# A change to a kernel

A Trainium2 kernel in Tile for eight cores. Each change is traced through the code before it is run; then its result is given, and at the end why.

## The inputs

From the reference program:

~~~python
D_MODEL = 1024
BATCH = 1
SEQ = 1024
DEPTH = 2
N_AB_LAYERS = (DEPTH + 1) // 2
N_C_LAYERS = DEPTH // 2
RG_WIDTH = D_MODEL
RG_BLOCKS = 8
RG_BLOCK_DIM = RG_WIDTH // RG_BLOCKS
RG_CONV = 4
RG_C = 8.0
HG_WIDTH = D_MODEL
HG_HEAD_DIM = 128
HG_HEADS = HG_WIDTH // HG_HEAD_DIM
HG_CHUNK = 64
AB_IN_WIDTH = 2 * RG_WIDTH + 4 * HG_WIDTH
AB_MIX_WIDTH = RG_WIDTH + HG_WIDTH
AB_SPLITS = [RG_WIDTH, 2 * RG_WIDTH, 2 * RG_WIDTH + HG_WIDTH,
             2 * RG_WIDTH + 2 * HG_WIDTH, 2 * RG_WIDTH + 3 * HG_WIDTH]
RW_WIDTH = 2 * D_MODEL
RW_HEAD_DIM = 64
RW_HEADS = RW_WIDTH // RW_HEAD_DIM
RW_LORA = 64
RMS_EPS = 1e-6
GN_EPS = 64e-5
kernel_name = "hybrid_rglru_hgrn2_rwkv7_trunk"
_first_inputs = setup_float32
_narrow_inputs = setup_float32
~~~

The reference program's inputs, by name, type and shape, before any split over the cores:

~~~text
x: bfloat16 [1, 1024, 1024]
ab_norm_g: bfloat16 [1, 1024]
ab_w_in: bfloat16 [1, 1024, 6144]
rg_conv_w: bfloat16 [1, 4, 1024]
rg_conv_b: bfloat16 [1, 1024]
rg_w_a: bfloat16 [1, 8, 128, 128]
rg_b_a: bfloat16 [1, 1024]
rg_w_x: bfloat16 [1, 8, 128, 128]
rg_b_x: bfloat16 [1, 1024]
rg_lambda: bfloat16 [1, 1024]
hg_lb_logits: bfloat16 [2, 1024]
hg_norm_g: bfloat16 [1, 128]
ab_w_out: bfloat16 [1, 2048, 1024]
c_norm_g: bfloat16 [1, 1024]
c_mu: bfloat16 [1, 6, 1024]
c_w_r: bfloat16 [1, 1024, 2048]
c_w_k: bfloat16 [1, 1024, 2048]
c_w_v: bfloat16 [1, 1024, 2048]
c_w_g: bfloat16 [1, 1024, 2048]
c_w0: bfloat16 [1, 2048]
c_w1: bfloat16 [1, 1024, 64]
c_w2: bfloat16 [1, 64, 2048]
c_a0: bfloat16 [1, 2048]
c_a1: bfloat16 [1, 1024, 64]
c_a2: bfloat16 [1, 64, 2048]
c_k_k: bfloat16 [1, 2048]
c_k_a: bfloat16 [1, 2048]
c_r_k: bfloat16 [1, 32, 64]
c_lnx_g: bfloat16 [1, 2048]
c_lnx_b: bfloat16 [1, 2048]
c_w_o: bfloat16 [1, 2048, 1024]
final_g: bfloat16 [1024]
~~~

## The kernel

This version passes the check below. Parts that the changes do not touch are left out, as marked.

~~~python
import math
from contextlib import ExitStack
from concourse import bass, mybir
from concourse import masks as cmasks
BF = mybir.dt.bfloat16
F32 = mybir.dt.float32
AF = mybir.ActivationFunctionType
OP = mybir.AluOpType
G8 = [list(range(8))]
AX = ("core_a", "core_b", "hbm")
W = 130
NEG = -math.exp(-0.5)
# ... lines 13 to 56 left out
def flat_rows(ap, n):
    nd = len(ap.shape)
    f = ap[tuple(slice(None) for _ in range(nd))].flatten()
    return f.rearrange("(r f) -> r f", r=n)
def kernel(tc, ins, outs):
    nc = tc.nc
# ... lines 63 to 69 stand in the diff
        kw = {}
        if bias is not None:
            kw["bias"] = bias
        if accum_out is not None:
            kw["accum_out"] = accum_out
        S.activation(out, in_, func, scale=scale, **kw)
    def ln_exp():
        S.preload_act_table_set("natural_log_exp_and_others")
    def exp_tanh():
        S.preload_act_table_set("exp_and_others")
    def flat(x):
        return x.rearrange("p a b -> p (a b)")
    def blk(x):
        return x.rearrange("p (c t) -> p c t", c=8)
    def blk4(x):
        return x.rearrange("p (c t) -> p c t", c=4)
    def a2a(out, in_, pattern, after=None):
        with tc.collective(replica_groups=G8, shared_outs=[out], sems=1) as cc:
            (recv,) = cc.sems
            inc = cc.remote_dma_broadcast_einops(out, in_, remote_sem=recv, **pattern)
            if after is not None:
                after()
            cc.wait_inc(recv, inc, acquire=[out])
    AG = dict(repeat="R p a f -> S p a R f")
    H = [slice(0, 512), slice(512, 1024)]
    HB = [slice(0, 4), slice(4, 8)]
    st_all = ExitStack()
    with st_all:
# ... lines 98 to 104 left out
        ident = cp.tile([128, 128], BF, name="ident")
        prowA = cp.tile([128, 128], BF, name="prowA")
        prowB = cp.tile([128, 128], BF, name="prowB")
        eps = cp.tile([128, 6], F32, name="eps")
        wrk = [wp.tile([128, 8, 256], BF, name=f"wrk{i}") for i in range(3)]
        wrk.append(wg_.tile([128, 8, 256], BF, name="wrk3"))
# ... lines 111 to 113 left out
        wout = wop.tile([128, 16, 1024], BF, name="wout")
        xown = hp.tile([128, 1024], BF, name="xown")
        xh = hp.tile([8, 1024], BF, name="xh")
        esel = hp.tile([8, W], BF, name="esel")
        ish = hp.tile([128, W], BF, name="ish")
        yg = hp.tile([128, 2, 8, W], BF, name="yg")
        DM = hp.tile([128, 48, 128], BF, name="DM")
        hT = rp.tile([128, 8, W], BF, name="hT")
# ... lines 122 to 127 left out
        ones = cp.tile([128, 128], BF, name="ones")
# ... lines 129 to 133 left out
        PC = {}
        npar = [0, 0]
        for s_, lst in enumerate((PA, PB)):
# ... lines 137 to 140 left out
        def col(name, i=0, n=1):
            s_, o = PC[name]
            return pcols[s_][:, o + i : o + i + n]
        def diag(out, cols, n):
            P.affine_select(
                out=out,
                in_=cols.unsqueeze(2).broadcast_to([128, n, 128]),
                compare_op=OP.is_equal,
                fill=0.0,
                base=0,
# ... lines 151 to 157 stand in the diff
            xnT = lw.tile([128, 8, 8, 128], BF, name="xnT")
            def ldw(j):
                nc.sync.dma_start(
# ... lines 161 to 167 left out
            ):
# ... lines 169 to 174 left out
                P.memset(prowA[:], 0.0)
                for i, v in enumerate((1e-6, 64e-5, 1.0, 1e-18, -math.log(2.0), 0.0)):
                    P.memset(eps[:, i : i + 1], v)
# ... lines 178 to 184 stand in the diff
                nc.sync.dma_start(out=wab[:, 1, :], in_=ins["rg_w_x"][0, 0])
                P.memset(prowB[:], 0.0)
                P.memset(esrc[:], 0.0)
# ... lines 188 to 232 left out
                P.memset(obd[:], 0.0)
                P.memset(obd[0:64, 0:64], 1.0)
                P.memset(obd[64:128, 64:128], 1.0)
# ... lines 236 to 244 stand in the diff
                    return pp.tile(shape or [128, 512], dt, name="pp")
                pa_t = pt([128, 128], BF)
                T.transpose(pa_t[:], prowA[:], ident[:])
# ... lines 248 to 250 left out
                sc = lp.tile([128, 16], F32, name="sc")
# ... lines 252 to 268 left out
                def proj(j, n):
                    ps = pt()
                    for k in range(8):
                        mm(ps[:], win[j][:, k, :], flat(xnT[:, k])[:, H[n]], start=(k == 0), stop=(k == 7))
                    return ps
                thf = lp.tile([128, 1024], F32, name="thf")
                for n in range(2):
                    ps = proj(3, n)
                    act(thf[:, H[n]], ps[:], AF.Tanh, scale=0.5)
                lf = lp.tile([128, 1024], F32, name="lf")
                ln_exp()
# ... lines 280 to 297 stand in the diff
                    for j in range(4):
                        mm(ps[:], dg[:, j, :], xa[:, 1 + j + 512 * n : 1 + j + 512 * n + 512], start=(j == 0), stop=(j == 3))
# ... lines 300 to 316 stand in the diff
                    ps = pt()
                    mm(ps[:], wab[:, 0, :], xc[:, H[n]])
                    act(thr[:, H[n]], ps[:], AF.Tanh, bias=sc[:, 11:12], scale=0.5)
# ... lines 320 to 368 stand in the diff
                    for t4 in range(4):
                        tb = tb4 * 4 + t4
# ... lines 371 to 384 stand in the diff
                        cc = c4 * 4 + c
                        if cc < 7:
                            mm(ps[:, c, :], ken[:, cc, :], vn[:, cc, :])
                    for c in range(4):
# ... lines 389 to 410 stand in the diff
        xi = {i: hq.tile([128, 8, 128], BF, name=f"xi{i}") for i in (2, 1, 4, 0, 3)}
        xi[5] = xig
        vstk, tstk = ExitStack(), ExitStack()
        XV = {}
        with tc.psum_pool(name="ph", bufs=1) as ph, tc.manual_schedule(engines=CORE3):
            V.scalar_tensor_tensor(cbd[:], obd[:], -1.0 / 64, ident[:], OP.mult, OP.add)
            for p in range(2):
                V.tensor_scalar(hc[:, p : p + 1], col("c_w0", p), 0.5, None, OP.mult)
                V.tensor_scalar(hc[:, 2 + p : 3 + p], col("c_a0", p), 0.5, None, OP.mult)
                V.tensor_scalar(hc[:, 4 + p : 5 + p], col("c_k_a", p), 0.5, None, OP.mult)
# ... lines 421 to 454 stand in the diff
                    ps = ph.tile([128, 4, 128], F32, name="lerp", bufs=3)
                    for d4 in range(4):
# ... lines 457 to 466 left out
            XV[2] = vpb.tile([128, 8, 8, 128], BF, name="xv2")
            a2a(XV[2][:], xi[2][:], AG)
            lerp(1)
# ... lines 470 to 475 stand in the diff
            S.copy(lo[64:128, :], sps[64:128, 128:256])
            a2a(lT[:], lo[:], dict(repeat="R p f -> S p R f"))
            for i in (0, 3, 5):
                lerp(i)
# ... lines 480 to 487 stand in the diff
        XV[5] = vgp.tile([128, 8, 8, 128], BF, name="xv5")
        a2a(XV[5][:], xi[5][:], AG)
        el = st_all.enter_context(tc.sbuf_pool(name="el", bufs=1, side="right", reuse_waits="tile"))
        AR = [el.tile([128, 8, 2, 128], BF, name=f"AR{p}") for p in range(2)]
        NB = [el.tile([128, 8, 128], BF, name=f"NB{p}") for p in range(2)]
        KI = [el.tile([128, 8, 128], BF, name=f"KI{p}") for p in range(2)]
        gate = el.tile([128, 2, 1024], BF, name="gate")
# ... lines 495 to 501 stand in the diff
        def proj2(ps, wi, p, xv, n):
            for k in range(8):
                mm(ps[:], wrk[wi][:, k, p * 128 : p * 128 + 128], flat(xv[:, k])[:, H[n]], start=(k == 0), stop=(k == 7))
        def pt2():
            return pp.tile([128, 512], F32, name="pp2")
# ... lines 507 to 514 left out
        def ssq(item):
            (n_, p_), ksq_ = item
            ps2 = pt2()
# ... lines 518 to 539 left out
        for p in range(2):
            for n in range(2):
                ps = pt2()
                mm(ps[:], lora2[64:128, p * 128 : p * 128 + 128], lTf[64:128, H[n]])
# ... lines 544 to 550 stand in the diff
            cn = tpb.tile([128, 8, 129], F32, name="cn", tag="thcn", bufs=2)
            V.tensor_tensor(cn[:, :, 0:128], cb, mid.broadcast_to([128, 8, 128]), OP.subtract)
# ... lines 553 to 558 left out
        for n, p in order:
            rl = tpb.tile([128, 512], F32, name="rl", bufs=2)
# ... lines 561 to 582 stand in the diff
            V.tensor_tensor(AR[p][:, HB[n], 1, :], blk4(ps[:]), Wp[p][:, HB[n], 1:129], OP.mult)
            act(rk[:, p, H[n]], ps[:], AF.Copy, scale=col("c_r_k", p))
        def vpart(ps, c):
            for j in range(2):
                for k in range(8):
                    mm(ps[:, j, :], XV[3][:, k, c + j, :], wrk[2][:, k, :], start=(j == 0 and k == 0), stop=(k == 7))
            for j in range(2):
                S.copy(VP[:, c + j, :, 0:3:2, :], ps[:, j, :].rearrange("p (a h v) -> p a h v", a=2, h=2))
        for n in range(2):
# ... lines 592 to 598 stand in the diff
        tstk.close()
        wo2 = st_all.enter_context(tc.sbuf_pool(name="wo2", bufs=1, side="right"))
        oT = wo2.tile([128, 2, 8, 128], BF, name="oT")
        yT = wo2.tile([128, 2, 1024], BF, name="yT")
        NPQ = 3
        PQ = [wo2.tile([128, 2, 2, 2, 128], BF, name=f"PQ{i}") for i in range(NPQ)]
        for i in range(NPQ):
            P.memset(PQ[i][:], 0.0)
        St = wo2.tile([128, 2, 2, 128], BF, name="St")
        P.memset(St[:, 0], 0.0)
        late = {}
        def load_late():
# ... lines 611 to 623 left out
        with (
# ... lines 625 to 627 left out
            tc.manual_schedule(engines=CORE3),
        ):
# ... lines 630 to 635 stand in the diff
                return VP[:, c, p, h : h + 2, :].rearrange("p a b -> p (a b)")
            def pre(c):
                b = B[c]
                def s12(h, which):
                    def f():
                        key = "M1" if which == 0 else "M2"
                        if key not in b:
                            b[key] = ck.tile([128, 2, 2, 256], BF, name=key, bufs=4)
                        src = NB if which == 0 else KI
# ... lines 645 to 651 stand in the diff
                        if "X" not in b:
                            b["X"] = ck.tile([128, 2, 2, 128], BF, name="X", bufs=4)
                        s = psp.tile([128, 2, 128], F32, name="ps")
# ... lines 655 to 660 stand in the diff
                    for p in range(2):
                        P.tensor_scalar(b["dg"][:, p, :], ident[:], GG[p][:, c : c + 1], None, OP.mult)
                    b["BK"] = ck.tile([128, 2, 2, 128], BF, name="BK", bufs=4)
                    s = psp.tile([128, 2, 2, 128], F32, name="ps")
# ... lines 665 to 673 stand in the diff
                b["R"] = R
                for p in range(2):
                    mm(R[:, p, :, 0:64], AR[p][:, c, 0, :], ident[:], start=(p == 0), stop=False)
                for p in range(2):
# ... lines 678 to 688 stand in the diff
                    nT = psp.tile([128, 2, 2, 128], F32, name="ps")
                    for p in range(2):
# ... lines 691 to 716 stand in the diff
                    pq_ = b["PQ"]
                    z = psp.tile([128, 2, 128], F32, name="ps")
                    for p in range(2):
                        mm(z[:, p, :], ident[:], AR[p][:, c, 1, :], start=True, stop=False)
# ... lines 721 to 727 stand in the diff
                    for p in range(2):
                        mm(mt[:, p, :], ident[:], b["dg"][:, p, :], start=True, stop=False)
# ... lines 730 to 736 stand in the diff
                    if c < 7:
                        sn = psp.tile([128, 2, 128], F32, name="ps")
                        for p in range(2):
                            for h in range(2):
                                mm(sn[:, p, hs(h)], b["BK"][:, p, 1, :], VP[:, c, p, 2 * h, :], start=(h == 0), stop=False)
# ... lines 742 to 778 stand in the diff
                def fa():
                    yc = psp.tile([128, 2, 256], F32, name="ps")
                    for p in range(2):
                        mm(yc[:, p, :], cbd[:], yT[:, p, sl], start=(p == 0))
                    y2 = ck.tile([128, 512], BF, name="y2", bufs=2)
# ... lines 784 to 789 stand in the diff
                    mm(vs[:], obd[:], d_["y2"][:])
# ... lines 791 to 834 stand in the diff
        with (
            tc.psum_pool(name="po", bufs=1) as po,
            tc.sbuf_pool(name="fin", bufs=1) as fp,
            tc.manual_schedule(engines=CORE3),
        ):
# ... lines 840 to 851 left out
            f1 = fp.tile([128, 1], F32, name="f1")
            V.tensor_tensor(f1[:], fs[:, 0:1], fs[:, 1:2], OP.add)
            f2 = fp.tile([128, 1], F32, name="f2")
# ... lines 855 to 861 left out
~~~

## The check

Each version is built for the chip and then run in the instruction-level simulator with its race detector on. The run must end, and the outputs must be finite and agree with the reference within bounds. A version can fail by a data race, a semaphore race, a deadlock, NaN or inf, wrong values, a read of memory that it has not written, or a refusal by the build. The simulator fills memory that was never written with NaN and refuses most reads of bytes that still belong to an earlier tile. Tile gives a tile its slot at its first write; tiles of one tag take their slots in the order in which the code first writes them, while other ready work may be reordered; a deadlock over slots is found when the kernel is built.

## Change 1, to the kernel above

~~~diff
--- before.py
+++ after.py
@@ -63,7 +63,7 @@
     V, S, P, T = nc.vector, nc.scalar, nc.gpsimd, nc.tensor
     pid = nc.partition_id()
     E = mybir.EngineType
-    CORE3 = {E.Activation, E.DVE, E.PE}
+    CORE3 = {E.Activation, E.DVE, E.PE, E.Pool}
     def mm(out, lhsT, rhs, start=True, stop=True):
         T.matmul(out, lhsT, rhs, start=start, stop=stop, skip_group_check=True)
     def act(out, in_, func, bias=None, scale=1.0, accum_out=None):
@@ -151,7 +151,8 @@
                 pattern=[[0, n], [-1, 128]],
                 channel_multiplier=1,
             )
-        lwstk = ExitStack()
+        lwstk, hpstk = ExitStack(), ExitStack()
+        hph = hpstk.enter_context(tc.psum_pool(name="hph", bufs=1))
         with lwstk:
             lw = lwstk.enter_context(tc.sbuf_pool(name="l1w", bufs=1))
             win = [lw.tile([128, 8, 128], BF, name=f"win{j}") for j in range(6)]
@@ -178,7 +179,7 @@
                 ln_exp()
                 for name, n in PA:
                     o = PC[name][1]
-                    S.dma_start(out=prowA[o : o + n, :], in_=flat_rows(ins[name], n))
+                    P.dma_start(out=prowA[o : o + n, :], in_=flat_rows(ins[name], n))
                 ldw(3)
                 ldw(0)
                 nc.sync.dma_start(out=wab[:, 0, :], in_=ins["rg_w_a"][0, 0])
@@ -236,9 +237,16 @@
                 P.tensor_scalar(obdh[:], obd[:], 0.5, None, OP.mult)
                 for p in range(2):
                     P.tensor_copy(bdm[:, p, :], obd[:])
+            hps = [hph.tile([128, 3, W], F32, name=f"hps{i}") for i in range(3)]
+            def hview(d):
+                return hps[d // 3][:, d % 3, :]
+            def hmix(c):
+                for d in range(8):
+                    for R_ in range(8):
+                        mm(hview(d), wout[:, c * 8 + R_, d * 128 : d * 128 + 128], yg[:, c, R_, :], start=False, stop=(R_ == 7 and c == 1))
             with (
                 tc.sbuf_pool(name="l1", bufs=1) as lp,
-                tc.psum_pool(name="pp", bufs=8) as pp,
+                tc.psum_pool(name="pp", bufs=5) as pp,
                 tc.manual_schedule(engines=CORE3),
             ):
                 def pt(shape=None, dt=F32):
@@ -280,18 +288,31 @@
                 act(lf[:], thf[:], AF.Ln, scale=sc[:, 8:9], bias=sc[:, 10:11])
                 xa = lp.tile([128, 1028], BF, name="xa")
                 P.memset(xa[:, 0:4], 0.0)
-                for n in range(2):
-                    ps = proj(0, n)
-                    V.tensor_copy(xa[:, 4 + 512 * n : 4 + 512 * n + 512], ps[:])
+                ys = lp.tile([128, 2, 8, W], BF, name="ys")
+                P.memset(ys[:, :, :, 0:2], 0.0)
+                st = lp.tile([128, 8, 128], BF, name="st")
+                P.memset(st[:, 0, :], 0.0)
+                kf = lp.tile([128, 1024], F32, name="kf")
+                cum = lp.tile([128, 1024], F32, name="cum")
+                V.tensor_scalar(kf[:], thf[:], sc[:, 9:10], sc[:, 8:9], OP.mult, OP.add)
+                ps = proj(0, 0)
+                V.tensor_copy(xa[:, 4:516], ps[:])
+                V.tensor_tensor_scan(cum[:], ones[:, 0:1].broadcast_to([128, 1024]), lf[:], 0.0, OP.mult, OP.add)
+                ps = proj(0, 1)
+                V.tensor_copy(xa[:, 516:1028], ps[:])
                 pb_t = pt([128, 128], BF)
                 T.transpose(pb_t[:], prowB[:], ident[:])
-                kf = lp.tile([128, 1024], F32, name="kf")
-                V.tensor_scalar(kf[:], thf[:], sc[:, 9:10], sc[:, 8:9], OP.mult, OP.add)
-                cum = lp.tile([128, 1024], F32, name="cum")
-                V.tensor_tensor_scan(cum[:], ones[:, 0:1].broadcast_to([128, 1024]), lf[:], 0.0, OP.mult, OP.add)
+                gap = [proj(1, n) for n in range(2)]
                 V.tensor_copy(pcols[1][:], pb_t[:, 0 : npar[1]])
                 for i in (2, 1, 4, 0, 3, 5):
                     diag(DM[:, i * 8 : i * 8 + 8, :], col("c_mu", i * 8, 8), 8)
+                exp_tanh()
+                sga = lp.tile([128, 1024], BF, name="sga")
+                sgb = lp.tile([128, 1024], BF, name="sgb")
+                def silu(dst, n, ps):
+                    sg = lp.tile([128, 512], F32, name="sg", tag="sgrr", bufs=2)
+                    act(sg[:], ps[:], AF.Tanh, scale=0.5)
+                    V.scalar_tensor_tensor(dst[:, H[n]], sg[:], 1.0, ps[:], OP.add, OP.mult)
                 xc = lp.tile([128, 1024], BF, name="xc")
                 for n in range(2):
                     ps = pt()
@@ -300,17 +321,11 @@
                     V.tensor_scalar(xc[:, H[n]], ps[:], col("rg_conv_b"), None, OP.add)
                 cumn = lp.tile([128, 8, 128], F32, name="cumn")
                 cb = blk(cum[:])
-                mid = cb[:, :, 63:64]
-                V.tensor_tensor(cumn[:], cb, mid.broadcast_to([128, 8, 128]), OP.subtract)
+                V.tensor_tensor(cumn[:], cb, cb[:, :, 63:64].broadcast_to([128, 8, 128]), OP.subtract)
                 gg = lp.tile([128, 8], F32, name="gg")
                 V.tensor_tensor(gg[:, 0:7].unsqueeze(2), cb[:, 1:8, 63:64], cb[:, 0:7, 63:64], OP.subtract)
-                ep = lp.tile([128, 8, 128], F32, name="ep")
-                en = lp.tile([128, 8, 128], F32, name="en")
-                act(en[:], cumn[:], AF.Exp, scale=-1.0)
-                act(gg[:, 0:7], gg[:, 0:7], AF.Exp)
-                act(ep[:], cumn[:], AF.Exp)
-                exp_tanh()
-                gap = [proj(1, n) for n in range(2)]
+                for n in range(2):
+                    silu(sga, n, gap[n])
                 thr = lp.tile([128, 1024], F32, name="thr")
                 thi = lp.tile([128, 1024], BF, name="thi")
                 for n in range(2):
@@ -320,49 +335,31 @@
                     ps = pt()
                     mm(ps[:], wab[:, 1, :], xc[:, H[n]])
                     act(thi[:, H[n]], ps[:], AF.Tanh, bias=sc[:, 12:13], scale=0.5)
+                ep = lp.tile([128, 8, 128], F32, name="ep")
+                en = lp.tile([128, 8, 128], F32, name="en")
+                tl = lp.tile([128, 1024], F32, name="tl")
+                a = lp.tile([128, 1024], F32, name="a", tag="cum")
+                asq = lp.tile([128, 1024], F32, name="asq", tag="lf")
+                gx = lp.tile([128, 1024], F32, name="gx", tag="thf")
+                V.scalar_tensor_tensor(gx[:], thi[:], 1.0, xc[:], OP.add, OP.mult)
+                act(tl[:], thr[:], AF.Tanh, scale=sc[:, 4:5], bias=sc[:, 4:5])
+                ln_exp()
+                act(en[:], cumn[:], AF.Exp, scale=-1.0)
+                act(gg[:, 0:7], gg[:, 0:7], AF.Exp)
                 ki = lp.tile([128, 8, 128], BF, name="ki")
                 ke = lp.tile([128, 7, 128], BF, name="ke")
                 V.tensor_tensor(ki[:], blk(kf[:]), en[:], OP.mult)
-                tl = lp.tile([128, 1024], F32, name="tl", tag="cumn")
-                a = lp.tile([128, 1024], F32, name="a", tag="cum")
-                asq = lp.tile([128, 1024], F32, name="asq", tag="lf")
-                act(tl[:], thr[:], AF.Tanh, scale=sc[:, 4:5], bias=sc[:, 4:5])
-                act(a[:], thr[:], AF.Exp, scale=sc[:, 4:5], bias=sc[:, 4:5])
-                act(asq[:], a[:], AF.Square)
                 V.tensor_tensor(ke[:], ki[:, 0:7], gg[:, 0:7].unsqueeze(2).broadcast_to([128, 7, 128]), OP.mult)
-                sga = lp.tile([128, 1024], BF, name="sga")
-                sgb = lp.tile([128, 1024], BF, name="sgb")
-                def silu(dst, n, ps):
-                    sg = lp.tile([128, 512], F32, name="sg", tag="sgrr", bufs=2)
-                    act(sg[:], ps[:], AF.Tanh, scale=0.5)
-                    V.scalar_tensor_tensor(dst[:, H[n]], sg[:], 1.0, ps[:], OP.add, OP.mult)
-                for n in range(2):
-                    silu(sga, n, gap[n])
-                V.scalar_tensor_tensor(asq[:], asq[:], 1.0, tl[:], OP.add, OP.mult)
-                for n in range(2):
-                    silu(sgb, n, proj(5, n))
-                ln_exp()
-                act(asq[:], asq[:], AF.Ln, scale=-1.0, bias=eps[:, 3:4])
-                act(asq[:], asq[:], AF.Exp, scale=0.5, bias=eps[:, 4:5])
-                gx = lp.tile([128, 1024], F32, name="gx", tag="en")
-                V.scalar_tensor_tensor(gx[:], thi[:], 1.0, xc[:], OP.add, OP.mult)
+                act(ep[:], cumn[:], AF.Exp)
                 qd = lp.tile([128, 8, 128], BF, name="qd")
                 for n in range(2):
                     ps = proj(2, n)
                     V.tensor_tensor(flat(qd[:])[:, H[n]], ps[:], flat(ep[:])[:, H[n]], OP.mult)
-                V.tensor_tensor(gx[:], asq[:], gx[:], OP.mult)
-                hsf = lp.tile([128, 1024], F32, name="hsf", tag="thf")
-                V.tensor_tensor_scan(hsf[:], a[:], gx[:], 0.0, OP.mult, OP.add)
-                ys = lp.tile([128, 2, 8, W], BF, name="ys")
-                P.memset(ys[:, :, :, 0:2], 0.0)
-                V.scalar_tensor_tensor(ys[:, 0, :, 2:W], blk(hsf[:]), 0.5, blk(sga[:]), OP.mult, OP.mult)
-                V.tensor_copy(ys[:, 0, 1:8, 1:2], ys[:, 0, 0:7, W - 1 : W])
-                a2a(yg[:, 0], ys[:, 0], dict(rearrange="R p S f -> S p R f"))
-                ken = lp.tile([128, 7, 128], BF, name="ken")
-                ps = pt([128, 8, 128], BF)
-                for c in range(7):
-                    T.transpose(ps[:, c, :], ke[:, c, :], ident[:])
-                S.copy(ken[:], ps[:, 0:7, :])
+                act(a[:], thr[:], AF.Exp, scale=sc[:, 4:5], bias=sc[:, 4:5])
+                act(asq[:], a[:], AF.Square)
+                V.scalar_tensor_tensor(asq[:], asq[:], 1.0, tl[:], OP.add, OP.mult)
+                act(asq[:], asq[:], AF.Ln, scale=-1.0, bias=eps[:, 3:4])
+                act(asq[:], asq[:], AF.Exp, scale=0.5, bias=eps[:, 4:5])
                 vn = lp.tile([128, 8, 128], BF, name="vn")
                 for tb4 in range(2):
                     ps = pt()
@@ -371,14 +368,20 @@
                         for k in range(8):
                             mm(ps[:, t4 * 128 : t4 * 128 + 128], xnT[:, k, tb, :], win[4][:, k, :], start=(k == 0), stop=(k == 7))
                     S.copy(flat(vn[:, tb4 * 4 : tb4 * 4 + 4, :]), ps[:])
+                ken = lp.tile([128, 7, 128], BF, name="ken")
+                ps = pt([128, 8, 128], BF)
+                for c in range(7):
+                    T.transpose(ps[:, c, :], ke[:, c, :], ident[:])
+                S.copy(ken[:], ps[:, 0:7, :])
+                exp_tanh()
                 sT = lp.tile([128, 8, 128], BF, name="sT")
-                st = lp.tile([128, 8, 128], BF, name="st")
-                P.memset(st[:, 0, :], 0.0)
                 for c4 in range(2):
                     ps = pt([128, 4, 128])
                     for c in range(4):
                         mm(ps[:, c, :], ki[:, c4 * 4 + c, :], qd[:, c4 * 4 + c, :])
                     V.tensor_tensor(sT[:, c4 * 4 : c4 * 4 + 4, :], ps[:], m2[:, 128:256].unsqueeze(1).broadcast_to([128, 4, 128]), OP.mult)
+                gbp = proj(5, 0)
+                dps = []
                 for c4 in range(2):
                     ps = pt([128, 4, 128])
                     for c in range(4):
@@ -389,22 +392,44 @@
                         cc = c4 * 4 + c
                         if cc < 7:
                             V.scalar_tensor_tensor(st[:, cc + 1, :], st[:, cc, :], gg[:, cc : cc + 1], ps[:, c, :], OP.mult, OP.add)
+                silu(sgb, 0, gbp)
+                ops = []
+                for c4 in range(2):
                     ps = pt([128, 4, 128])
                     for c in range(4):
                         cc = c4 * 4 + c
                         mm(ps[:, c, :], vn[:, cc, :], sT[:, cc, :], start=True, stop=False)
                         mm(ps[:, c, :], st[:, cc, :], qd[:, cc, :], start=False, stop=True)
-                    o2 = lp.tile([128, 512], BF, name="o2")
-                    act(o2[:], flat(ps[:]), AF.Square)
+                    ops.append(ps)
+                silu(sgb, 1, proj(5, 1))
+                V.tensor_tensor(gx[:], asq[:], gx[:], OP.mult)
+                hsf = lp.tile([128, 1024], F32, name="hsf", tag="lf")
+                V.tensor_tensor_scan(hsf[:], a[:], gx[:], 0.0, OP.mult, OP.add)
+                ln_exp()
+                rrs = []
+                for c4 in range(2):
+                    o2 = lp.tile([128, 512], BF, name="o2", bufs=2)
+                    act(o2[:], flat(ops[c4][:]), AF.Square)
                     pss = pt()
                     mm(pss[:], ones[:], o2[:])
                     rr = lp.tile([128, 512], F32, name="rr", tag="sgrr", bufs=2)
                     act(rr[:], pss[:], AF.Ln, scale=1.0 / 128, bias=eps[:, 0:1])
                     act(rr[:], rr[:], AF.Exp, scale=-0.5)
+                    rrs.append(rr)
+                V.scalar_tensor_tensor(ys[:, 0, :, 2:W], blk(hsf[:]), 0.5, blk(sga[:]), OP.mult, OP.mult)
+                V.tensor_copy(ys[:, 0, 1:8, 1:2], ys[:, 0, 0:7, W - 1 : W])
+                a2a(yg[:, 0], ys[:, 0], dict(rearrange="R p S f -> S p R f"))
+                for c4 in range(2):
+                    rr = rrs[c4]
                     V.scalar_tensor_tensor(rr[:], rr[:], sc[:, 13:14], sgb[:, H[c4]], OP.mult, OP.mult)
-                    V.tensor_tensor(ys[:, 1, c4 * 4 : c4 * 4 + 4, 2:W], ps[:], rr[:].rearrange("p (a b) -> p a b", a=4), OP.mult)
+                    V.tensor_tensor(ys[:, 1, c4 * 4 : c4 * 4 + 4, 2:W], ops[c4][:], rr[:].rearrange("p (a b) -> p a b", a=4), OP.mult)
                 V.tensor_copy(ys[:, 1, 1:8, 1:2], ys[:, 1, 0:7, W - 1 : W])
                 a2a(yg[:, 1], ys[:, 1], dict(rearrange="R p S f -> S p R f"))
+                for d in range(8):
+                    ds_ = slice(d * 128, d * 128 + 128)
+                    mm(hview(d), xown[:, ds_], ish[:], start=(d % 3 == 0), stop=False)
+                    mm(hview(d), xh[:, ds_], esel[:], start=False, stop=False)
+                hmix(0)
         h2stk = ExitStack()
         hq = h2stk.enter_context(tc.sbuf_pool(name="hq", bufs=1, side="right"))
         lo = hq.tile([128, 128], BF, name="lo")
@@ -421,34 +446,23 @@
                 V.tensor_scalar(hc[:, 6 + p : 7 + p], col("c_k_a", p), -0.5, 1.0, OP.mult, OP.add)
                 V.tensor_scalar(hc[:, 8 + p : 9 + p], col("c_lnx_g", p), 0.5, None, OP.mult)
                 V.tensor_scalar(hc[:, 10 + p : 11 + p], col("c_lnx_b", p), 0.5, None, OP.mult)
-            hps = [ph.tile([128, 2, W], F32, name=f"hps{i}") for i in range(4)]
             sps = ph.tile([128, 256], F32, name="sps")
             h2 = hq.tile([128, 8, W], BF, name="h2")
-            for d in range(8):
-                o = hps[d // 2][:, d % 2, :]
-                ds_ = slice(d * 128, d * 128 + 128)
-                mm(o, xown[:, ds_], ish[:], start=(d % 2 == 0), stop=False)
-                mm(o, xh[:, ds_], esel[:], start=False, stop=False)
-            for c in range(2):
-                for d in range(8):
-                    o = hps[d // 2][:, d % 2, :]
-                    for R in range(8):
-                        mm(o, wout[:, c * 8 + R, d * 128 : d * 128 + 128], yg[:, c, R, :], start=False, stop=(R == 7 and c == 1))
-                    if c == 1 and d % 2 == 1:
-                        i = d // 2
-                        act(h2[:, 2 * i : 2 * i + 2, :], hps[i][:], AF.Square)
+            hmix(1)
+            for i in range(3):
+                nd = 3 if i < 2 else 2
+                act(h2[:, 3 * i : 3 * i + nd, :], hps[i][:, 0:nd], AF.Square)
             for d in range(8):
                 mm(sps[:, 0:W], ones[:], h2[:, d, :], start=(d == 0), stop=(d == 7))
             rst = hq.tile([128, W], F32, name="rst")
             rsb = hq.tile([128, W], F32, name="rsb")
             act(rst[:], sps[:, 0:W], AF.Ln, scale=1.0 / 1024, bias=eps[:, 0:1])
             act(rsb[:], rst[:], AF.Exp, scale=-0.5)
-            exp_tanh()
             u = hq.tile([128, 8, W], BF, name="u")
             dl = hq.tile([128, 8, 128], BF, name="dl")
             for n in range(2):
                 for d in range(4 * n, 4 * n + 4):
-                    V.scalar_tensor_tensor(u[:, d, :], hps[d // 2][:, d % 2, :], col("c_norm_g", d), rsb[:], OP.mult, OP.mult)
+                    V.scalar_tensor_tensor(u[:, d, :], hview(d), col("c_norm_g", d), rsb[:], OP.mult, OP.mult)
                 V.tensor_tensor(dl[:, HB[n]], u[:, HB[n], 1:129], u[:, HB[n], 2:130], OP.subtract)
             def lerp(i):
                 for n in range(2):
@@ -470,6 +484,7 @@
             lerp(4)
             for d in range(8):
                 mm(sps[:, 0:128], lora1[:, d, :], xi[1][:, d, :], start=(d == 0), stop=(d == 7))
+            exp_tanh()
             act(lo[0:64, :], sps[0:64, 0:128], AF.Tanh)
             for d in range(8):
                 mm(sps[:, 128:256], lora1[:, d, :], xi[4][:, d, :], start=(d == 0), stop=(d == 7))
@@ -480,8 +495,10 @@
                 if i != 5:
                     XV[i] = (vp if i == 3 else vpb).tile([128, 8, 8, 128], BF, name=f"xv{i}")
                     a2a(XV[i][:], xi[i][:], AG)
-            for i in range(4):
-                (S.copy if i % 2 else V.tensor_copy)(hT[:, 2 * i : 2 * i + 2, :], hps[i][:])
+            for i in range(3):
+                nd = 3 if i < 2 else 2
+                (S.copy if i % 2 else V.tensor_copy)(hT[:, 3 * i : 3 * i + nd, :], hps[i][:, 0:nd])
+        hpstk.close()
         h2stk.close()
         hstk.close()
         vgp = st_all.enter_context(tc.sbuf_pool(name="vg", bufs=1, side="right"))
@@ -495,7 +512,7 @@
         bonv = el.tile([128, 2, 1024], BF, name="bonv")
         rk = el.tile([128, 2, 1024], BF, name="rk")
         VP = el.tile([128, 8, 2, 3, 64], BF, name="VP")
-        P.memset(VP[:, :, :, 1, :], 0.0)
+        V.memset(VP[:, :, :, 1, :], 0.0)
         pstk = ExitStack()
         pp = pstk.enter_context(tc.psum_pool(name="pp2", bufs=8))
         pstk.enter_context(tc.manual_schedule(engines=CORE3))
@@ -544,7 +561,7 @@
                 act(tha[p][:, H[n]], ps[:], AF.Tanh, bias=hc[:, 2 + p : 3 + p], scale=0.5)
         for p in range(2):
             cum = tpb.tile([128, 1025], F32, name="cum")
-            P.memset(cum[:, 0:1], 0.0)
+            V.memset(cum[:, 0:1], 0.0)
             V.tensor_tensor_scan(cum[:, 1:1025], ones[:, 0:1].broadcast_to([128, 1024]), th[p][:], 0.0, OP.add, OP.add)
             cb = blk(cum[:, 0:1024])
             mid = cb[:, :, 64:65]
@@ -561,22 +578,27 @@
             act(rl[:], sss[(n, p)][:], AF.Ln)
             act(ri[p][:, H[n]], rl[:], AF.Exp, scale=-0.5)
         def kpart(n, p):
-            def f():
-                hn = H[n]
+            hn = H[n]
+            d_ = {}
+            def f1():
                 kk = tp.tile([128, 512], BF, name="kk", bufs=2)
                 V.tensor_scalar(kk[:], kr[p][:, hn], col("c_k_k", p), None, OP.mult)
                 V.scalar_tensor_tensor(kk[:], ri[p][:, hn], 1e12, kk[:], OP.min, OP.mult)
+                d_["kk"] = kk
+            def f2():
+                kk = d_["kk"]
                 nb = tp.tile([128, 512], BF, name="nb", bufs=2)
                 V.tensor_scalar(nb[:], tha[p][:, hn], -0.5, -0.5, OP.mult, OP.add)
                 V.tensor_tensor(nb[:], nb[:], kk[:], OP.mult)
                 V.tensor_tensor(NB[p][:, HB[n]], blk4(nb[:]), Wn[p][:, HB[n]], OP.mult)
                 V.tensor_tensor(AR[p][:, HB[n], 0, :], blk4(kk[:]), Wp[p][:, HB[n], 0:128], OP.mult)
+            def f3():
                 kaf = tp.tile([128, 512], BF, name="kaf", bufs=2)
                 V.tensor_scalar(kaf[:], tha[p][:, hn], hc[:, 4 + p : 5 + p], hc[:, 6 + p : 7 + p], OP.mult, OP.add)
                 V.tensor_tensor(kaf[:], kr[p][:, hn], kaf[:], OP.mult)
                 V.tensor_tensor(KI[p][:, HB[n]], blk4(kaf[:]), Wn[p][:, HB[n]], OP.mult)
                 V.tensor_tensor(rk[:, p, hn], rk[:, p, hn], kaf[:], OP.mult)
-            return f
+            return [f1, f2, f3]
         def rpart(n, p):
             ps = pt2()
             proj2(ps, 1, p, XV[0], n)
@@ -592,7 +614,8 @@
             for p in range(2):
                 rpart(n, p)
                 if n == 0:
-                    kpart(0, p)()
+                    for f in kpart(0, p):
+                        f()
         for c in (0, 2):
             vpart(pp.tile([128, 2, 256], F32, name="pp2"), c)
         pstk.close()
@@ -630,6 +653,18 @@
             B = [dict() for _ in range(8)]
             m2b = m2[:].unsqueeze(1).broadcast_to([128, 2, 256])
             mLb = mL[:].unsqueeze(1).broadcast_to([128, 2, 128])
+            load = [0.0, 0.0]
+            def pick(n):
+                ca, cd = 50 + n * 0.84, 65 + n * 1.04
+                if load[0] + ca <= load[1] + cd:
+                    load[0] += ca
+                    return 0
+                load[1] += cd
+                return 1
+            def ev(out, in_, n):
+                (S.copy if pick(n) == 0 else V.tensor_copy)(out, in_)
+            def dve(n):
+                load[1] += 65 + n * 1.04
             def hs(h):
                 return slice(h * 64, h * 64 + 64)
             def vwin(c, p, h):
@@ -645,7 +680,20 @@
                         s = psp.tile([128, 2, 256], F32, name="ps")
                         for p in range(2):
                             mm(s[:, p, :], src[p][hs(h), c, :], AR[p][hs(h), c].rearrange("p a b -> p (a b)"), start=(p == 0))
-                        V.tensor_tensor(b[key][:, :, h], s[:], m2b, OP.mult)
+                        dst = b[key][:, :, h]
+                        if pick(512) == 0:
+                            S.copy(dst, s[:])
+                            P.affine_select(
+                                out=dst.rearrange("p a (q t) -> p a q t", q=2),
+                                in_=dst.rearrange("p a (q t) -> p a q t", q=2),
+                                compare_op=OP.is_ge,
+                                fill=0.0,
+                                base=-1,
+                                pattern=[[0, 2], [1, 2], [1, 128]],
+                                channel_multiplier=-1,
+                            )
+                        else:
+                            V.tensor_tensor(dst, s[:], m2b, OP.mult)
                     return f
                 def s3(h):
                     def f():
@@ -655,6 +703,7 @@
                         for p in range(2):
                             mm(s[:, p, :], AR[p][hs(h), c, 0, :], NB[p][hs(h), c, :], start=(p == 0))
                         V.tensor_tensor(b["X"][:, :, h], s[:], mLb, OP.mult)
+                        dve(256)
                     return f
                 def bkf():
                     b["dg"] = ck.tile([128, 2, 128], BF, name="dg", bufs=4)
@@ -665,9 +714,8 @@
                     for p in range(2):
                         mm(s[:, p, 0, :], NB[p][:, c, :], b["dg"][:, p, :], start=(p == 0))
                         mm(s[:, p, 1, :], KI[p][:, c, :], b["dg"][:, p, :], start=False)
-                    V.tensor_copy(b["BK"][:], s[:])
-                fs_ = [s12(0, 0), s3(0), s12(1, 0), s3(1), s12(0, 1), s12(1, 1)]
-                return fs_ + ([bkf] if c < 7 else [])
+                    ev(b["BK"][:], s[:], 512)
+                return [s12(0, 0), s3(0), s12(1, 0), s3(1), s12(0, 1), s12(1, 1)], ([bkf] if c < 7 else [])
             def r0(c):
                 b = B[c]
                 R = prp.tile([128, 2, 2, 128], F32, name="R")
@@ -678,11 +726,11 @@
                     for h in range(2):
                         mm(R[:, p, h, 64:128], b["M2"][:, p, h, 0:128], VP[:, c, p, 2 * h, :], start=False, stop=False)
                 b["Xc"] = b["X"]
+                Rs = ck.tile([128, 2, 2, 128], BF, name="Rs", bufs=4)
+                ev(Rs[:], R[:], 512)
+                b["Rs"] = Rs
             def level_a(c, lev):
                 b = B[c]
-                R = b["R"]
-                Rs = ck.tile([128, 2, 2, 128], BF, name="Rs", bufs=4)
-                S.copy(Rs[:], R[:])
                 xt_ = b["M1"][:, :, :, 0:128] if lev == 0 else b["XT"][:]
                 Xc = b["Xc"]
                 if lev < 6:
@@ -691,26 +739,32 @@
                         for h in range(2):
                             mm(nT[:, p, h, :], Xc[:, p, h, :], xt_[:, p, h, :])
                     XTn = ck.tile([128, 2, 2, 128], BF, name="XT", bufs=5)
-                    S.copy(XTn[:], nT[:])
+                    ev(XTn[:], nT[:], 512)
                     if lev < 5:
                         nX = psp.tile([128, 2, 2, 128], F32, name="ps")
                         for p in range(2):
                             for h in range(2):
                                 mm(nX[:, p, h, :], xt_[:, p, h, :], Xc[:, p, h, :])
                         Xn = ck.tile([128, 2, 2, 128], BF, name="Xn", bufs=5)
-                        V.tensor_copy(Xn[:], nX[:])
+                        ev(Xn[:], nX[:], 512)
                         b["Xc"] = Xn
+                    b["XT"] = XTn
+                b["xt_"] = xt_
+            def level_b(c, lev):
+                b = B[c]
+                R, xt_, Rs = b["R"], b["xt_"], b["Rs"]
                 for p in range(2):
                     for h in range(2):
                         mm(R[:, p, h, :], xt_[:, p, h, :], Rs[:, p, h, :], start=False, stop=(lev == 6))
                 if lev < 6:
-                    b["XT"] = XTn
-            def pqev(c):
-                b = B[c]
-                pq_ = PQ[c % NPQ]
-                b["PQ"] = pq_
-                for h in range(2):
-                    (S.copy if h == 0 else V.tensor_copy)(pq_[:, :, h, :, h * 64 : h * 64 + 64], b["R"][:, :, h].rearrange("p a (b d) -> p a b d", b=2))
+                    Rn = ck.tile([128, 2, 2, 128], BF, name="Rs", bufs=4)
+                    ev(Rn[:], R[:], 512)
+                    b["Rs"] = Rn
+                else:
+                    pq_ = PQ[c % NPQ]
+                    b["PQ"] = pq_
+                    for h in range(2):
+                        ev(pq_[:, :, h, :, h * 64 : h * 64 + 64], R[:, :, h].rearrange("p a (b d) -> p a b d", b=2), 256)
             def post(c):
                 b = B[c]
                 def zf():
@@ -721,7 +775,7 @@
                         for h in range(2):
                             mm(z[:, p, :], pq_[:, p, h, 0, :], b["M1"][:, p, h, 128:256], start=False, stop=(h == 1))
                     b["Z"] = ck.tile([128, 2, 128], BF, name="Z")
-                    S.copy(b["Z"][:], z[:])
+                    ev(b["Z"][:], z[:], 256)
                 def mf():
                     pq_ = b["PQ"]
                     mt = psp.tile([128, 2, 128], F32, name="ps")
@@ -730,7 +784,7 @@
                         for h in range(2):
                             mm(mt[:, p, h * 64 : h * 64 + 64], pq_[:, p, h, 0, :], b["BK"][:, p, 0, h * 64 : h * 64 + 64], start=False, stop=(h == 1))
                     b["MT"] = ck.tile([128, 2, 128], BF, name="MT")
-                    V.tensor_copy(b["MT"][:], mt[:])
+                    ev(b["MT"][:], mt[:], 256)
                 def sf():
                     pq_ = b["PQ"]
                     s_ = St[:, c % 2]
@@ -742,37 +796,66 @@
                                 mm(sn[:, p, hs(h)], b["BK"][:, p, 0, :], pq_[:, p, h, 1, hs(h)], start=False, stop=False)
                             mm(sn[:, p, :], b["MT"][:, p, :], s_[:, p, :], start=False, stop=True)
                         V.tensor_tensor(St[:, (c + 1) % 2], sn[:], bdm[:], OP.mult)
+                        dve(256)
+                def yf():
+                    pq_ = b["PQ"]
+                    s_ = St[:, c % 2]
                     y = psp.tile([128, 2, 128], F32, name="ps")
                     for p in range(2):
                         for h in range(2):
                             mm(y[:, p, :], vwin(c, p, h), b["M2"][:, p, h, 128:256], start=(h == 0), stop=False)
                             mm(y[:, p, :], pq_[:, p, h, 1, :], b["M1"][:, p, h, 128:256], start=False, stop=False)
                         mm(y[:, p, :], s_[:, p, :], b["Z"][:, p, :], start=False, stop=True)
-                    S.copy(yT[:, :, c * 128 : c * 128 + 128], y[:])
-                return [zf] + ([mf] if c < 7 else []) + [sf]
+                    ev(yT[:, :, c * 128 : c * 128 + 128], y[:], 256)
+                return ([mf, zf, sf, yf]) if c < 7 else [zf, yf]
             def vlate(c):
-                return lambda: vpart(psp.tile([128, 2, 256], F32, name="ps"), c)
+                d_ = {}
+                def f(j):
+                    def g_():
+                        if j == 0:
+                            d_["ps"] = psp.tile([128, 2, 256], F32, name="ps")
+                        ps = d_["ps"]
+                        for k in range(4 * (j % 2), 4 * (j % 2) + 4):
+                            mm(ps[:, j // 2, :], XV[3][:, k, c + j // 2, :], wrk[2][:, k, :], start=(j == 0 and k == 0), stop=(k == 7))
+                        if j == 3:
+                            for i in range(2):
+                                S.copy(VP[:, c + i, :, 0:3:2, :], ps[:, i, :].rearrange("p (a h v) -> p a h v", a=2, h=2))
+                                load[0] += 264
+                    return g_
+                return [f(j) for j in range(4)]
             def gpart(p, n):
-                def f():
-                    ps = psp.tile([128, 512], F32, name="ps")
-                    proj2(ps, 3, p, XV[5], n)
-                    sg = ck.tile([128, 512], F32, name="sg", bufs=2)
-                    act(sg[:], ps[:], AF.Tanh, scale=0.5)
-                    V.scalar_tensor_tensor(gate[:, p, H[n]], sg[:], 1.0, ps[:], OP.add, OP.mult)
-                return f
+                d_ = {}
+                def f(j):
+                    def g_():
+                        if j == 0:
+                            d_["ps"] = psp.tile([128, 512], F32, name="ps")
+                        ps = d_["ps"]
+                        for k in range(2 * j, 2 * j + 2):
+                            mm(ps[:], wrk[3][:, k, p * 128 : p * 128 + 128], flat(XV[5][:, k])[:, H[n]], start=(k == 0), stop=(k == 7))
+                        if j == 3:
+                            sg = ck.tile([128, 512], F32, name="sg", bufs=2)
+                            act(sg[:], ps[:], AF.Tanh, scale=0.5)
+                            load[0] += 478
+                            V.scalar_tensor_tensor(gate[:, p, H[n]], sg[:], 1.0, ps[:], OP.add, OP.mult)
+                            dve(512)
+                    return g_
+                return [f(j) for j in range(4)]
             def bonus(p, n):
-                def f():
+                d_ = {}
+                def fa():
                     vt_ps = psp.tile([128, 4, 128], F32, name="ps")
                     for c4 in range(4):
                         c = 4 * n + c4
                         mm(vt_ps[:, c4, :], vwin(c, p, 0), ident[:], start=(c4 == 0), stop=False)
                         mm(vt_ps[:, c4, :], vwin(c, p, 1), ident[:], start=False, stop=True)
-                    vt = ck.tile([128, 512], BF, name="vt", bufs=2)
-                    S.copy(vt[:], flat(vt_ps[:]))
+                    d_["vt"] = ck.tile([128, 512], BF, name="vt", bufs=2)
+                    ev(d_["vt"][:], flat(vt_ps[:]), 512)
+                def fb():
                     ps2 = psp.tile([128, 512], F32, name="ps")
                     mm(ps2[:], obdh[:], rk[:, p, H[n]])
-                    V.tensor_tensor(bonv[:, p, H[n]], ps2[:], vt[:], OP.mult)
-                return f
+                    V.tensor_tensor(bonv[:, p, H[n]], ps2[:], d_["vt"][:], OP.mult)
+                    dve(512)
+                return [fa, fb]
             def gn(g):
                 sl = slice(g * 256, g * 256 + 256)
                 d_ = {}
@@ -784,6 +867,8 @@
                     act(y2[:], flat(yc[:]), AF.Square)
                     ycb = ck.tile([128, 2, 256], F32, name="ycb", bufs=1)
                     V.tensor_copy(ycb[:], yc[:])
+                    load[0] += 478
+                    dve(512)
                     d_.update(ycb=ycb, y2=y2)
                 def fb():
                     vs = psp.tile([128, 512], F32, name="ps")
@@ -791,44 +876,67 @@
                     rl = ck.tile([128, 2, 256], F32, name="rlg", bufs=1)
                     act(flat(rl[:]), vs[:], AF.Ln, scale=1.0 / 64, bias=eps[:, 1:2])
                     act(rl[:], rl[:], AF.Exp, scale=-0.5)
+                    load[0] += 1000
+                    d_["rl"] = rl
+                def fc():
                     yn = ck.tile([128, 2, 256], BF, name="yn", bufs=1)
-                    V.tensor_tensor(yn[:], d_["ycb"][:], rl[:], OP.mult)
+                    V.tensor_tensor(yn[:], d_["ycb"][:], d_["rl"][:], OP.mult)
                     for p in range(2):
                         V.tensor_scalar(yn[:, p], yn[:, p], hc[:, 8 + p : 9 + p], hc[:, 10 + p : 11 + p], OP.mult, OP.add)
                     V.tensor_tensor(yn[:], yn[:], bonv[:, :, sl], OP.add)
                     V.tensor_tensor(oT[:, :, 2 * g : 2 * g + 2, :], yn[:].rearrange("p a (b c) -> p a b c", b=2), gate[:, :, sl].rearrange("p a (b c) -> p a b c", b=2), OP.mult)
-                return [fa, fb]
+                    load[1] += 1800
+                return [fa, fb, fc]
+            start = [(7 * c) // 2 for c in range(8)]
             queue = []
-            for f in pre(0) + pre(1):
+            def put(fs_, step):
+                queue.extend((step * 4, f) for f in fs_)
+            pres = [pre(c) for c in range(8)]
+            for f in pres[0][0] + pres[1][0]:
                 f()
-            for g in range(4):
-                cs = (2 * g, 2 * g + 1)
-                if g < 3:
-                    queue += pre(2 * g + 2) + pre(2 * g + 3)
-                if g == 0:
-                    queue += [vlate(4), kpart(1, 0), vlate(6), kpart(1, 1)]
-                if g == 1:
-                    queue += [load_late, exp_tanh, gpart(0, 0), gpart(1, 0), gpart(0, 1), gpart(1, 1), ln_exp]
-                    queue += [bonus(0, 0), bonus(1, 0), bonus(0, 1), bonus(1, 1)]
-                if g == 2:
-                    queue += gn(0)
-                if g == 3:
-                    queue += gn(1) + gn(2)
-                for c in cs:
-                    r0(c)
-                slots = 14
-                for lev in range(7):
-                    for c in cs:
-                        level_a(c, lev)
-                        n_ = -(-len(queue) // slots)
-                        for _ in range(n_):
-                            queue.pop(0)()
-                        slots -= 1
-                for c in cs:
-                    pqev(c)
-                pa, pb = post(cs[0]), post(cs[1])
-                queue = [pa[0], pa[1], pb[0]] + ([pb[1], pa[2], pb[2]] if g < 3 else [pa[2], pb[1]])
-            for f in queue + gn(3):
+            put(pres[0][1], start[2] - 1)
+            put(pres[2][0], start[2] - 1)
+            put(kpart(1, 0), start[3])
+            put(pres[1][1], start[3] - 1)
+            put(pres[3][0], start[3] - 1)
+            put(vlate(4) + kpart(1, 1), start[4] - 2)
+            put(pres[2][1] + pres[4][0], start[4] - 1)
+            put(vlate(6) + pres[3][1] + pres[5][0], start[5] - 1)
+            put([load_late, exp_tanh] + gpart(0, 0) + gpart(1, 0) + gpart(0, 1) + gpart(1, 1) + [ln_exp], start[6] - 1)
+            put(pres[4][1] + pres[6][0], start[6] - 1)
+            put(bonus(0, 0) + bonus(1, 0) + pres[5][1], start[7] - 1)
+            put(pres[7][0], start[7] - 1)
+            put(bonus(0, 1) + bonus(1, 1) + pres[6][1], 31)
+            nstep = start[7] + 7
+            done = [0]
+            def pop(pos):
+                n_, cnt, best = 0, 0, 0
+                for dl_, _ in queue:
+                    cnt += 1
+                    left = max(1, dl_ - pos)
+                    best = max(best, -(-cnt // left))
+                for _ in range(best):
+                    if queue:
+                        queue.pop(0)[1]()
+            for step in range(nstep):
+                act_c = [c for c in range(8) if start[c] <= step < start[c] + 7]
+                for c in act_c:
+                    if step == start[c]:
+                        r0(c)
+                pos = step * 4
+                for i, c in enumerate(act_c):
+                    level_a(c, step - start[c])
+                    pop(pos + 2 * i)
+                    level_b(c, step - start[c])
+                    pop(pos + 2 * i + 1)
+                    if step == start[c] + 6:
+                        urgent = [((step + 4) * 4, f) for f in post(c)]
+                        queue[0:0] = urgent
+                        if c in (1, 3, 5):
+                            put(gn(c // 2), 31)
+            for _, f in queue:
+                f()
+            for f in gn(3):
                 f()
         wo, fgb, og = late["wo"], late["fgb"], late["og"]
         a2a(og[:], oT[:], dict(rearrange="R p c S f -> S p c R f"))
~~~

### Trace

1. Hunks in order.
- `CORE3` gains `E.Pool`, so Pool follows code order in those regions.
- `hph` PSUM pool on `hpstk`. The `prowA` loads move from `S` to `P`.
- `hps` becomes three [128,3,W] tiles with `hview`/`hmix`; `pp` drops from 8 to 5 bufs.
- l1 reorder: `ys`, `st`, `kf`, `cum` and `gap` move earlier. `tl` loses tag `cumn`, `gx` takes `thf`, `hsf` takes `lf`, and `o2` gets 2 bufs. `ops` and `rrs` are held. `hmix(0)` moves here.
- h phase: `hmix(1)`, `h2`/`hT` in threes, later `exp_tanh`, `hpstk.close()`.
- Two memsets move to `V`; `kpart` is split in three.
- Chunk loop: `ev`/`pick`, a Pool `affine_select` mask, `level_a`/`level_b`, split `post`, `vlate`, `gpart`, `bonus`, `gn`, and a deadline queue.

2. PSUM count. One `hps` tile is 3·130·4 = 1560 B, one bank. The l1 phase has 3 + 5 = 8 banks; the h phase has 3 + `sps` 1 + `lerp` 3 = 7. `hpstk.close()` precedes `pp2` with 8. Psum pools in lines 161 to 232, if any, are left out.

3. Do the `hps` flags keep sums intact? `start=(d % 3 == 0)` is d = 0, 3, 6, the first write in each bank. The Trainium skill's PSUM page says such a matmul clears the bank's bits, and later matmuls without it overwrite where the bit is clear. So d = 1 overwrites, and the `xh`, `hmix(0)` and `hmix(1)` matmuls add. d = 7 is `hps[2][:, 1]`; the third slot of tile 2 is unwritten, and `nd = 2` keeps `h2` and `hT` off it. Closed.

4. Can five `pp` slots deadlock? Live tiles:
- `gap` holds 2. The convolution takes 2, and `thr`/`thi` take 4 in turn; `silu(sga, n, gap[n])` precedes the latter, so the gap slots free.
- `gbp`, two state tiles, `ops[0]` and `ops[1]` make 5. `proj(5, 1)` takes a slot freed by the state updates or `silu(sgb, 0, gbp)`, all earlier on S and V.
- Then `ops` 2, `proj(5, 1)`, `pss` 2 make 5.
No release lies behind its waiter. Closed.

5. Shared l1 tags.
- `gx` on `thf`: its readers, `lf`'s activation and `kf`, come earlier.
- `a` on `cum`: the readers `cumn` and `gg` come earlier.
- `hsf` and `asq` both on `lf`: the last read of `asq` is `V.tensor_tensor(gx[:], asq[:], gx[:], OP.mult)`, just before the scan that writes `hsf`.
- `sgrr`: four `sg` are consumed before `rr` 0 and 1, which fill the two slots together.
Growth is 4 KiB for `tl` and 1 KiB for `o2`; the total cannot be formed from the printed lines.

6. Activation tables. `tl` (Tanh) precedes `ln_exp()`; the Exp, Square and Ln group follows. `exp_tanh()` precedes `silu(sgb...)`, and `ln_exp()` precedes `rr`. In h, Ln/Exp run before the moved `exp_tanh()`, which precedes the `lo` Tanh. In the loop, `exp_tanh`, gparts and `ln_exp` are contiguous in the queue; urgent posts inserted among them only use copies on S. The `gn` items are appended behind. Closed.

7. Pool order. In l1 its printed lines run memsets of `xa`, `ys`, `st`, then `diag` into `DM`, then the two exchanges. `diag` waits for `pcols[1]`, whose V copy needs only PE's transpose and earlier V work. No instruction before an exchange waits on that exchange, and all cores follow the same order. The `prowA` DMAs come after its Pool memset; Tile generates the wait. The old HWDGE queue could not cast, so the dtypes already agree.

8. The new mask. `S.copy(dst, s[:])` goes to SBUF, then Pool selects in place. Pool never touches PSUM, and each partition stays on its core. The value is −1 − p + q + t ≥ 0: q = 0 keeps t > p, q = 1 keeps t ≥ p. `sT` uses `m2[:, 128:256]` as an inclusive causal mask, which agrees for q = 1. The strict half agrees with `AR[..., 0, :]` using `Wp[..., 0:128]`. The construction of `m2` is left out. Matmuls read M1/M2 after the select, as Tile tracks.

9. Level arithmetic. Level 0 uses `M1[..., 0:128]`; `level_a` stores the current `xt_` separately from the new `XT`, so `level_b` adds the current power. `Rs` is refreshed after `r0` and after each level below 6. At level 6, R goes to `PQ`. No stale name is used.

10. Queue, by hand. `start` = 0,3,7,10,14,17,21,24. Cumulative items: 7 through `pres[2]`, 17 through `pres[3]`, 24 through `kpart(1, 1)`, 31 through `pres[4]`, 42 through `pres[5]`, 61 through `ln_exp`, 68 through `pres[6]`, 79 through `pres[7]`, 84 the last bonus/`bkf`.
- Steps 0 to 2 pop 2 each (6); steps 3 to 5 pop 4 each (18). `pres[2]` is complete before step 7.
- Step 6 pops 19 and 20, then `post(0)` goes to the front: mf, zf here, sf and yf in step 7. Item 26, the first of `pres[4]`, comes in step 8, so the fifth `M1` finds the first one released.
- Step 9: after item 28, `post(1)` is popped, two per call. `pres[3]` (12 to 17) precedes `r0(3)` at step 10.
- Step 13 reaches 42 before `post(2)`; `r0(4)` has `pres[4]`, `vlate(4)` and both `kpart(1, p)`.
- Step 16 reaches 54 and drains `post(3)`; step 19 reaches 68; step 20 holds `post(4)`, with its `bkf` at item 62.
- Step 22 reaches 79, so `r0(7)` at step 24 is ready. `bkf` 5 is item 73, before `post(5)` at step 23; `bkf` 6 is item 84, popped at step 25, before `post(6)` at step 27.
- Step 30 inserts `post(7)`, flushed before `gn(3)`.
No key is missing.

11. Chunk-loop slots. M1/M2/X/BK/dg have 4: `pres[6]` (step 18 on) follows `post(2)`, and `pres[7]` follows `post(3)`. At most two chunks are active, so XT and Xn need about 4 of 5. Consecutive R tiles overlap by two at most; the bufs of `prp` are left out, but the old pairs also held two. `PQ[c % 3]` is rewritten at c + 3, after `post(c)`. `St`: `yf(c)` reads slot c%2 before `sf(c+1)` overwrites it.

12. Held `psp` tiles. `vlate(4)` opens at step 5 and closes at step 7, with about ten other `ps` tiles between. Does that starve? Those others are each evacuated by copies issued right after their matmuls, and slots come from a free pool, so one held bank only lowers the number available. The bufs of `psp` are left out; nothing printed needs more than about three live. `vlate` starts its bank once, at j = 0, k = 0; `gpart` at k = 0.

13. `gn` inputs. `gn(0)` is appended behind items 80 to 83, so `bonv` and `gate` are written. `ycb`, `rlg` and `yn` with one buffer are serial through fa, fb, fc. `vt` and `kk` live only between adjacent parts.

14. Weighing. No certain fault was found. The riskiest new access is the write of `M1` for chunk 4 into chunk 0's slot, closed by `queue[0:0] = urgent`, which places `post(0)` ahead of `pres[4]`. The remaining risk is unseen pool sizes and psum pools at start-up. A pass is forecast.

Verdict before the run: it passes the check (chance of passing: 77 in 100).

### Result

The version passed the check.

## Why change 1 passed

A near version read memory that it had not written, or went out of bounds:

~~~text
concourse.bass_interp.WorkerFailure: Worker process crashed during simulation: 1 (exit code 1), 2 (exit code 1), 3 (exit code 1), 4 (exit code 1), 5 (exit code 1), 6 (exit code 1), 7 (exit code 1), 8 (exit code 1)
Worker 1 raised RuntimeError: Attempt to read data for sbuf tensor bonv_1064 (id: 112) accessed memory that's potentially conflicting with
- xi0_754 (line 436, id: 94)
- xi3_755 (line 436, id: 95)
- h2_775 (line 450, id: 96)
~~~

From that version to this one:

~~~diff
--- before.py
+++ after.py
@@ -932,7 +932,7 @@
                     if step == start[c] + 6:
                         urgent = [((step + 4) * 4, f) for f in post(c)]
+                        queue[0:0] = urgent
                         if c in (1, 3, 5):
-                            urgent += [((step + 7) * 4, f) for f in gn(c // 2)]
-                        queue[0:0] = urgent
+                            put(gn(c // 2), 31)
             for _, f in queue:
                 f()
~~~

The place most easily broken is the order of `bonus` and `gn` in one queue. `fc` reads `bonv[:, :, sl]`, which only `fb` of `bonus` writes; it also reads `gate`, written by `gpart`. The code decides it: items run in the order in which they stand in `queue`, and a deadline only sets how many are popped.

All `bonus` items are put before the step loop starts. With this version's `put(gn(c // 2), 31)` the norm parts are appended behind them: `gn(0)` follows items 69 to 72, the first-half bonus, and items 80 to 84. By the pop counts its `fc` comes out in step 25.

The near version joined `gn(c // 2)` to `urgent`, and `queue[0:0] = urgent` put it in front. For c = 1 that happens in step 9, after item 28, so `fc` of `gn(0)` came out in step 10, long before item 69. It therefore read `bonv` before any write, in bytes that `xi0`, `xi3` and `h2` had held, as the message says. The message names no reading instruction; the `yn` add in `fc` is the only read of `bonv` in the printed code, and it precedes the `gate` product. `gate` was unwritten there too, by the queue order.

`post(c)` stays urgent in both versions: it fills `yT` and frees `M1`, and needs no late bonus.

The trace in hindsight. The deciding step is 13: "`gn(0)` is appended behind items 80 to 83, so `bonv` and `gate` are written". The counts of step 10 hold on recount: 84 items, post(0) at the front in step 6, item 79 reached in step 22, item 84 in step 25.

Step 14 ranked the `M1` slot of chunk 4 as the riskiest access, whereas the near version broke at `bonv`; step 13 had closed that.

Steps 2, 5, 8, 11 and 12 left open PSUM pools, the SBUF total, `m2`, and the bufs of `prp` and `psp`. The pass settles that this version builds, fits and masks correctly in the simulator; it says nothing about a chip.

To carry over. When work is moved into a queue whose urgent items jump to the front, check for each item put there that the items writing what it reads are already popped or stand before it, since here the deadline changes only the pop rate and not the order.
